# A change to a kernel

A Trainium2 kernel in raw Bass. Each change is traced through the code before it is run; then its result is given, and at the end why.

## The inputs

From the reference program:

~~~python
D_MODEL = 1024
BATCH = 1
SEQ = 256
DEPTH = 2
CHUNK = 64
RET_HEADS = 4
RET_DK = 128
RET_DV = 256
CA_HEADS = 8
CA_DH = 64
CA_LEFT_CHUNKS = 8
REL_CLIP = 256
DA_HEADS = 4
DA_DH = 64
Q_BLOCK = 128
FFN_HIDDEN = -(-8 * D_MODEL // (3 * 256)) * 256
ROPE_THETA = 10000.0
LN_EPS = 1e-5
NEG_INF = -1e30
DEEPNORM_ALPHA = (2.0 * DEPTH) ** 0.25
DEEPNORM_BETA = (8.0 * DEPTH) ** -0.25
N_BRANCHES = 3
RET_QK_W = RET_HEADS * RET_DK
RET_V_W = RET_HEADS * RET_DV
CA_W = CA_HEADS * CA_DH
DA_QK_W = 2 * DA_HEADS * DA_DH
DA_V_W = DA_HEADS * 2 * DA_DH
IN_WIDTHS = (RET_QK_W, RET_QK_W, RET_V_W, RET_V_W, CA_W, CA_W, CA_W, DA_QK_W, DA_QK_W, DA_V_W, N_BRANCHES * D_MODEL)
IN_IS_VALUE = (False, False, True, False, False, False, True, False, False, True, False)
IN_TOTAL = sum(IN_WIDTHS)
D_CONV = 256
CONV_GROUPS = 4
CONV_WIDTH = 3
D_GMLP = 256
GMLP_HEADS = 4
GMLP_HEAD_DIM = D_GMLP // GMLP_HEADS
GMLP_CHUNK = 128
HEAD_DIM = 64
NSA_HEADS = 8
NSA_KV_HEADS = 2
def setup_inputs(seed=0):
    out = dict(first_inputs(seed))
    for name, value in second_inputs(seed + 1).items():
        if name != "x":
            out[name + "_2"] = value
    return out
def setup_inputs(seed=0):
    import zlib
    import numpy as np
    out = dict(_drawn_inputs(seed))
    spreads = {}
    factors = {'ret_norm_g': 8.0,
     'ca_rel_bias': 8.0,
     'da_lambda_q1': 3.632,
     'da_norm_g': 8.0,
     'b_merge': 3.212,
     'ck_b1_2': 3.155}
    for name, (base, spread) in spreads.items():
        noise = np.random.default_rng([zlib.crc32(name.encode()), seed]).standard_normal(out[name].shape)
        drawn = base * np.exp(spread * noise) if base else spread * noise
        out[name] = __import__('jax').numpy.asarray(drawn.astype(out[name].dtype))
    for name, factor in factors.items():
        out[name] = (out[name] * factor).astype(out[name].dtype)
    return out
~~~

## The kernel

This version passes the check below. Parts that the changes do not touch are left out, as marked.

~~~python
from contextlib import ExitStack
import math
import numpy as np
import concourse.bass as bass
from concourse import mybir
from concourse.alu_op_type import AluOpType as ALU
F = mybir.dt.float32
R = mybir.dt.float32r
BF = mybir.dt.bfloat16
ACT = mybir.ActivationFunctionType
AX = mybir.AxisListType.X
DEPTH = 2
D = 1024
S = 256
FF = 2816
ALPHA = (2.0 * DEPTH) ** 0.25
EPS = 1e-5
# ... lines 18 to 20 left out
UNIT = 2048
SHARE1 = 0.4
SHARE2 = 1.4
PART = 1.44
NRAW = 3
NHL = 3
# ... lines 27 to 70 left out
class Signal:
    def __init__(self, sem, step, at):
        self.sem, self.step, self.at, self.count = sem, step, at, 0
    def up(self, *events):
        self.count += self.step
        for x in events:
            self.at[x] = self.sem, self.count
        return self.sem
    @property
    def now(self):
        return self.sem, self.count
class Counted:
    def then_inc(self, sem, n):
        return self
# ... lines 85 to 93 left out
    def wait_ge(self, sem, value):
        if self.e is not None and value > self.seen.get(sem, 0):
            self.seen[sem] = value
            self.e.wait_ge(sem, value)
# ... lines 98 to 127 left out
        self.full, self.free = ("full", ring.name, n), ("free", ring.name, n)
        self.before = before
# ... lines 130 to 133 left out
    def take(self):
        slot = self.order.pop(0)
        self.n += 1
        u = Use(self, slot, self.n, self.latest[slot])
        self.latest[slot] = u.free
        return u
# ... lines 140 to 148 left out
def mm3(e, out, l, r, start, stop):
    e.matmul(out, l[0], r[0], start=start, stop=False)
    e.matmul(out, l[0], r[1], start=False, stop=False)
    return e.matmul(out, l[1], r[0], start=False, stop=stop)
# ... lines 153 to 174 left out
    for _ in b if all_ else ():
# ... lines 176 to 199 left out
def chain(*gens):
    for g in gens:
        if callable(g):
            g = g() or ()
        yield from g
class Plan:
    def __init__(self, mem, I):
        self.m, self.I = mem, I
# ... lines 208 to 212 left out
        self.PB = Ring("PB", [m["psum"][:, i, :] for i in range(8)])
# ... lines 214 to 218 left out
        self.XT, self.O1, self.O2 = m["xt"], m["o1"], m["o2"]
        self.BT = m["gb"].rearrange("p a (b c) -> p (a b) c", c=S)
        self.xv = 0
        self.half = None
        self.flip = True
    def add(self, kind, *args):
        self.steps.append((kind, args))
    def new(self):
        self.ids += 1
        return self.ids
    def small(self, n):
# ... lines 230 to 259 left out
    def settled(self):
        out, k, low = [], 0, {}
        def begin():
            nonlocal k
            out.append(("load", (k, self.units[k][0])))
            out.append(("high", (k, self.units[k][1])))
            k += 1
            return k - 1
# ... lines 268 to 285 left out
    src = w[r0:r0 + kt * 128, c0:c0 + nc].rearrange("(k p) c -> p k c", p=128)
# ... lines 287 to 289 left out
def by_pair(a, k, c):
    return a.rearrange("p (k g c) -> p k g c", k=8, g=2)[:, k, c, :]
def xt_events(v, i=None):
    return [("xt", v, 1, 3)] if i is None else [("xt", v, i, 3)]
def script(P):
    m, I = P.m, P.I
    XT, O1, O2, X = P.XT, P.O1, P.O2, m["x"]
    PB, TH, TM, RT, ER, ET = P.PB, P.TH, P.TM, P.RT, P.ER, P.ET
    C = P.C
    add = P.add
# ... lines 300 to 302 left out
    def turn_split(src, nk, dst, k0, src_events, before, i, out, scale=1.0, taken=()):
        for g in range(0, nk, 4):
            n = min(4, nk - g)
            b = PB.take()
            d = [dst[:, z, k0 + g:k0 + g + n, i * 128:(i + 1) * 128] for z in (0, 1)]
            last = g + 4 >= nk
            add("turn_split", b, [src[:, (g + k) * 128:(g + k + 1) * 128] for k in range(n)], src_events, taken if last else (),
                d, before, out(g, n), scale)
            PB.give(b)
    def n_parts(w, r, c0, src, src_events, banks, first, last, after=()):
        segs, n = wk(w, r * 128, 4, c0, 512)
# ... lines 314 to 320 stand in the diff
    def in_halves(pieces, more=lambda: None):
        turn, affine = P.half
        P.half = None
        pieces(0, 0, (0, 1))
        more()
# ... lines 326 to 332 left out
        P.ahead = NHL
        P.tick()
        P.tick()
    def proj_n(w, c0, after=()):
        b = [PB.take(), PB.take()]
        v = P.xv
        if P.half:
            P.ahead = 1
            us = [P.unit(*wk(w, r * 128, 4, c0, 512)) for r in (0, 4)]
            def pieces(n, i, parts):
                for p in parts:
                    add("n_piece", us[n], b[i], XT, 4 * n, 2 * p, i, p, xt_i(v, i, 2 * n + p), n == 0 and p == 0, n == 1 and p == 1, i == 1 and p == 1)
# ... lines 345 to 353 stand in the diff
        banks = []
        for c in range(ncols):
            if c % 2 == 0:
                banks.append(PB.take())
            for k0 in range(0, nk, 4):
                last = c == ncols - 1 and k0 == nk - 4
# ... lines 360 to 363 left out
        P.res = banks
    def t_unit(*args):
        for _ in t_parts(*args):
            pass
        return P.res
    def t_proj(w, c0, nk=8, cols=256, src=None, src_events=None, after=()):
        segs, n = wk(w, 0, nk, c0, cols)
        if src is None:
            src, src_events = XT, xt_events(P.xv)
# ... lines 373 to 375 left out
    def first_units(two, more):
        P.ahead = 1
        v = P.xv
        us = [P.unit(segs, UNIT) for segs in two]
        bs = [PB.take() for _ in two]
        def pieces(n, i, parts):
            for p in [q for p in parts for q in (2 * p, 2 * p + 1)]:
                add("first_piece", us[n], bs[n], i, p, xt_i(v, i, p), p == 0 and i == 0, p == 3, i == 1 and p == 3)
# ... lines 384 to 390 stand in the diff
        def stats(i, between=lambda: None):
            add("ln_stats", i, acc[i], smalls[i], new)
            between()
            add("ln_norm", i, acc[i], smalls[i], new, ("x turned", v, i))
            PB.give(*acc[i])
        def turn(i):
            banks[i] = [PB.take() for _ in range(2)]
# ... lines 398 to 412 stand in the diff
        for t in tail[:3]:
            t()
# ... lines 415 to 436 stand in the diff
            P.ahead = NHL - c
# ... lines 438 to 444 stand in the diff
    def ffn(f, gate_up, down, scale, before, setup=iter(())):
        v = P.xv
        def up(j, b=None, n=False):
# ... lines 448 to 454 stand in the diff
            TH.give(th)
            if n:
                def turn():
                    tb = PB.take()
                    add("ffn_turn", tb, tm, h, free, ("ht", f, j))
                    PB.give(tb)
                    TM.give(tm)
                P.later(1, turn)
                return
            add("ffn_split", tm, h, free, ("ht", f, j))
            TM.give(tm)
        def dn_unit(d):
# ... lines 467 to 484 stand in the diff
            for i in range(2):
                for c in range(2):
                    dn(d, u, i, c)
            for j in (2 * d + 3, 2 * d + 4):
                up(j)
            next(setup, None)
        for _ in setup:
            pass
        up(21)
        us = [dn_unit(9)]
        P.ahead = 2
# ... lines 496 to 499 left out
        P.ahead = NHL
        return acc, [lambda d=d, c=c: dn(d, us[d - 9], 1, c) for d in (9, 10) for c in range(2)]
    def score_pair(q, k, js, i, bias, mask, rs, q_events):
        bs, ers = [PB.take() for _ in range(2)], [ER.take() for _ in range(2)]
        K = 128 * (i + 1)
# ... lines 505 to 510 left out
    def slots(tasks):
# ... lines 512 to 519 left out
    def weigh(er, er_event, heads, i, ob, first, v_of, odim, v_events, after=()):
        K, T = 128 * (i + 1), i + 1
# ... lines 522 to 524 left out
        P.flip = not P.flip
# ... lines 526 to 576 left out
        src = bass.AP(rb.tensor, l * 8 * 513 + 129, [[1, 128], [513, 8], [1, 256]])
# ... lines 578 to 589 left out
        o.update(bm=bm, bmh=bmh, nlam=nlam)
    def first(l, o, now, nxt):
        w_in = I["w_in"][l]
        q0, k0, q1, k1, v0, v1, sg, gn = (m[n] for n in ("q0", "k0", "q1", "k1", "v0", "v1", "sg", "gn"))
# ... lines 594 to 623 left out
        def merge(br, w_br, src, nk, src_events):
            bmh = o["bmh"]
            for u in range(4):
# ... lines 627 to 632 left out
                after = [("branch read", l, br)] if u == (3 if nk == 8 else 2) else []
# ... lines 634 to 666 left out
        def ca_attention():
            def K(hh, j):
                return k1[64 * hh:64 * hh + 64, j, :]
            def bias(js, hh, i):
# ... lines 671 to 698 left out
            tms = {}
# ... lines 700 to 707 left out
        def da_attention():
            def K(hh, j):
                return k0[64 * hh:64 * hh + 64, j, :]
            obs, tms = {}, {}
# ... lines 712 to 749 left out
        mix(chain(linear_b(), lambda: at.mark("B"), at.until("retention"), linear_c(), P.flush, lambda: at.mark("C"),
                  lambda: merge(0, I["w_branch_a"][l], O1, 8, [("o1 ret", l)]), lambda: at.mark("a"),
                  at.until("ca"), lambda: merge(1, I["w_branch_b"][l], O2, 4, [("o2 ca", l)]), at.until("da"),
                  lambda: merge(2, I["w_branch_c"][l], O1, 4, [("o1 da", l)])),
            chain(retention, lambda: at.mark("retention"), at.until("B"), ca_attention,
                  lambda: at.mark("ca"), at.until("C"), da_attention, lambda: at.mark("da")), SHARE1)
# ... lines 756 to 763 stand in the diff
        def gate_up(j):
            src = wf[:, :, :, j * 128:(j + 1) * 128]
            return [(lambda a, g=g: a.rearrange("p (k g c) -> p k g c", k=8, g=2)[:, :, g, :], src[:, :, g, :])
                    for g in range(2)]
        f = ("first", l)
        acc, tail = ffn(f, gate_up, I["w_ffn_out"][l], 1.0, ("branch read", l, 1), nxt)
        layer_norm(acc, o["bm"][:, 40:56], ("cols",) + o["tag"], tail)
    def swiglu(l, which, before, setup=iter(())):
        def gate_up(j):
            return [(lambda a, g=g: a.rearrange("p (k g c) -> p k g c", k=8, g=2)[:, :, g, :],
                     I[f"ffn{which}_{n}_2"][l][:, j * 128:(j + 1) * 128].rearrange("(k p) f -> p k f", p=128))
                    for g, n in enumerate(("gate", "up"))]
# ... lines 776 to 803 left out
        o.update(cols=cols, pet=pet)
    def second(l, o, nxt):
# ... lines 806 to 809 left out
        acc, tail = swiglu(l, 1, ("ht read", ("first", 1) if l == 0 else ("second", 0, 2), 10))
# ... lines 811 to 902 left out
        def gmlp(i):
            bk, zz = uv, sg[:, 0, :].rearrange("p (i c) -> p i c", i=2)
            t1, th = TM.take(), TH.take()
            st, mv, rs = P.small(6), P.small(2), P.small(1)
# ... lines 907 to 924 left out
        def nsa():
# ... lines 926 to 954 left out
            def task(i, bno, jp):
# ... lines 956 to 980 left out
                def end():
# ... lines 982 to 987 left out
            new, old = [], []
# ... lines 989 to 1013 left out
        for _ in proj_n(w_in, 768):
            pass
        uv = P.res
        early = weave([gmlp(0), gmlp(1), both()], 3)
        mix(chain(lin_cmp(), lin_k(), lin_gates(), lin_q(0)), early, 0.6, False)
        steps = nsa()
        mix(chain(lin_v(), lin_q(1), lin_conv()), steps, SHARE2, False)
# ... lines 1021 to 1035 stand in the diff
        P.o1_read = ("o1 read", "second", l)
        layer_norm(acc, cols[:, 28:44], cols_event, out_end(I["w_out_2"][l], acc, [[("o1 nsa", l, i)] for i in range(2)], P.o1_read))
        if l == DEPTH - 1:
            add("last_in", l)
        acc, tail = swiglu(l, 2, ("ht read", ("second", l, 1), 10), nxt)
        layer_norm(acc, cols[:, 44:60], cols_event, tail, final=l == DEPTH - 1)
    add("start")
    P.o1_read = None
# ... lines 1044 to 1056 left out
class Signals:
    def __init__(self, sems, at):
        self.matmul = Signal(sems["matmul"], 1, at)
        self.high = Signal(sems["high"], 1, at)
# ... lines 1061 to 1065 left out
        self.x, self.ident, self.const, self.gb, self.stage, self.gn, self.lv, self.pes, self.w2, self.w1, self.gw, self.out0, self.out1 = (
            Signal(sems[n], 16, at) for n in ("x", "ident", "const", "gb", "stage", "gn", "lv", "pes", "w2", "w1", "gw", "out0", "out1"))
# ... lines 1068 to 1073 left out
def sync_engine(e, P, steps, T, s, I, out_ap):
# ... lines 1075 to 1083 left out
        for view, src in segs:
# ... lines 1085 to 1088 left out
        for src, r0, r1 in loads:
            e.dma_start(m["stage"][r0:r1, :], src).then_inc(s.stage.up(("stage",) + tag), 16)
    def first_in(l, lv, src):
        gn = m["gn"]
        e.wait_ge(*T["gn read", "first", l - 1] if l else (None, 0))
        e.dma_start(gn[:, 0:256], I["ret_norm_g"][l].partition_broadcast(128)).then_inc(s.gn.up(), 16)
        e.dma_start(gn[:, 256:384], I["da_norm_g"][l].partition_broadcast(128)).then_inc(s.gn.up(("gn", "first", l)), 16)
# ... lines 1096 to 1099 left out
        e.dma_start(P.BT[:, :, :], src).then_inc(s.gb.up(("bias in", l)), 16)
    def second_in(l, gw):
# ... lines 1102 to 1106 left out
        e.wait_ge(*T["gn read", "second", l - 1] if l else T["gn read", "first", 1])
# ... lines 1108 to 1122 left out
    def ln_last(i, acc, small, v, x_before):
        for c in range(2):
            e.wait_ge(*T["last", i, c])
            out = s.out1 if i else s.out0
            e.dma_start(out_ap[0, i * 128:(i + 1) * 128, c * 512:(c + 1) * 512], m["x"][:, i, c * 512:(c + 1) * 512]).then_inc(out.up(("out", i)), 16)
    def end():
# ... lines 1129 to 1132 left out
def tensor_engine(e, P, steps, T, s):
    m = P.m
    XT, O1, O2 = P.XT, P.O1, P.O2
    ident, ai = P.C("ident"), m["ai"]
    done = s.matmul
    def hl(g, n):
        return m["hl"][:, g % NHL, 0, 0:n], m["hl"][:, g % NHL, 1, 0:n]
    def turn(b, blocks, *events):
        for k, x in enumerate(blocks):
            ins = e.transpose(b.ap[:, k * 128:(k + 1) * 128], x, ident)
        ins.then_inc(done.up(b.full, *events), 1)
# ... lines 1144 to 1155 left out
    def n_part(g, b, src, r, k0, i, src_events, first, last, after):
        hi, lo = (x.rearrange("p (k c) -> p k c", k=4) for x in hl(g, UNIT))
# ... lines 1158 to 1165 left out
        if k0:
            ins.then_inc(done.up(b.full, *((("used", g),) + tuple(after) if i else ())), 1)
    def n_piece(g, b, src, r, k0, i, half, x_event, first, last, used):
        hi, lo = (x.rearrange("p (k c) -> p k c", k=4) for x in hl(g, UNIT))
# ... lines 1170 to 1176 left out
        ins.then_inc(done.up(b.full, *([("used", g)] if used else [])), 1)
    def first_piece(g, b, i, p, x_event, first, last, used):
        hi, lo = (x.rearrange("p (k c) -> p k c", k=8) for x in hl(g, UNIT))
# ... lines 1180 to 1186 left out
        if last:
            ins.then_inc(done.up(b.full, *([("used", g)] if used else [])), 1)
    def t_part(g, n, nk, view, b, c, k0, last, src, src_events, after):
        hi, lo = hl(g, n)
# ... lines 1191 to 1198 left out
        if last or (c % 2 and k0 == nk - 4):
            ins.then_inc(done.up(b.full, *([("used", g)] + list(after) if last else [])), 1)
    def ln_turn(i, banks, v):
        X = m["x"]
        for q, b in enumerate(banks):
# ... lines 1204 to 1238 stand in the diff
        for x in events:
            e.wait_ge(*T[x])
        for n in range(2):
            for hh, b in enumerate(bs):
                if n == 0:
# ... lines 1244 to 1256 left out
    def values(ob, first, et, outs, v_events, after):
# ... lines 1258 to 1266 left out
        ins.then_inc(done.up(ob.full, et.free, *after), 1)
# ... lines 1268 to 1318 left out
    def gates(l, g, b, tm, x_events):
        hi, lo = (x.rearrange("p (k c) -> p k c", k=8) for x in hl(g, 192))
# ... lines 1321 to 1332 left out
    def kv_values(g, b, i, k0, x_events):
        hi, lo = (x.rearrange("p (k c) -> p k c", k=8) for x in hl(g, UNIT))
# ... lines 1335 to 1341 left out
        if i and k0:
            ins.then_inc(done.up(b.full, ("used", g)), 1)
    def gmlp_mix(l, i, b, zz, cols, cols_event):
        wt = m["wt"]
        e.wait_ge(*T[b.before])
        e.wait_ge(*T["gmlp v", l, i])
# ... lines 1348 to 1350 left out
        ins.then_inc(done.up(b.full, ("wt read", l), ("gmlp read", l)), 1)
# ... lines 1352 to 1376 left out
def scalar_engine(e, P, steps, T, s):
    m = P.m
    X, XT = m["x"], P.XT
    done = s.act
    def masks():
        e.wait_ge(*T["ident"])
        e.activation(m["ai"], P.C("ident"), ACT.Copy).then_inc(done.up("ai"), 1)
    def high(k, n):
        e.wait_ge(*T["raw", k])
        e.wait_ge(*T["used", k - NHL] if k >= NHL else (None, 0))
        e.activation(m["hl"][:, k % NHL, 0, 0:n], m["raw"][:, k % NRAW, 0:n], ACT.Copy).then_inc(s.high.up(("high", k)), 1)
    def turn_split(b, blocks, events, taken, dst, before, out, scale):
# ... lines 1389 to 1393 left out
        src = b.ap[:, 0:n].rearrange("p (a c) -> p a c", a=a)
        e.activation(dst[0], src, ACT.Copy, scale=scale).then_inc(done.up(("split high", b.full)), 1)
    def turn_copy(b, blocks, events, taken, dst, before, out, scale):
# ... lines 1397 to 1400 left out
        e.activation(dst, b.ap[:, 0:n * 128].rearrange("p (k t) -> p k t", k=n), ACT.Copy, scale=scale).then_inc(done.up(b.free, *out), 1)
    def copy(b, src, dst, scale, before, out):
# ... lines 1403 to 1405 left out
        e.activation(dst, src, ACT.Copy, scale=scale).then_inc(done.up(b.free, *out), 1)
    def silu_gate(l, b, th, tm, dst, before, out):
        e.wait_ge(*T[b.full])
        e.wait_ge(*T[th.before])
        e.activation(th.ap, b.ap, ACT.Tanh, scale=0.5).then_inc(done.up(th.full), 1)
    def ln_norm(i, acc, small, v, x_before):
        st, mv, rs, nb = small
        e.wait_ge(*T["nb", v, i])
        e.wait_ge(*T[x_before])
# ... lines 1415 to 1442 stand in the diff
            ga = b.ap.rearrange("p (i g c) -> p i g c", i=2, g=2)[:, :, 0, :]
            tha = tha.rearrange("p (i c) -> p i c", i=2)
        e.wait_ge(*T[b.full])
        e.wait_ge(*T[th.before])
        e.activation(tha, ga, ACT.Tanh, scale=0.5).then_inc(done.up(th.full), 1)
    def ffn_turn(tb, tm, h, before, out):
        e.wait_ge(*T[tb.full])
        e.wait_ge(*T[before])
        e.activation(h[:, 0], tb.ap[:, 0:256], ACT.Copy).then_inc(done.up(("high",) + out), 1)
    def ffn_split(tm, h, before, out):
        e.wait_ge(*T[tm.full])
        e.wait_ge(*T[before])
        e.activation(h[:, 0], tm.ap[:, 0:256], ACT.Copy).then_inc(done.up(("high",) + out), 1)
    def soft(b, n, K, nm, er, rs):
# ... lines 1457 to 1461 left out
    def weigh(tb, blocks, er, er_event, et, flip):
        if flip:
# ... lines 1464 to 1466 left out
            e.activation(et.ap[:, 0:w], tb.ap[:, 0:w], ACT.Copy).then_inc(done.up(et.full, tb.free), 1)
# ... lines 1468 to 1474 left out
    def merge_split(l, u, mt, dst):
        e.wait_ge(*T["merged", l, u])
        e.wait_ge(*T["branch read", l, 2])
        e.activation(dst[0], mt.rearrange("p (c t) -> p c t", c=2), ACT.Copy, scale=0.5 / ALPHA).then_inc(done.up(("merge high", l, u)), 1)
    def ret_values(l, h, ob, er, v0, tm, ss, rs, sg):
        e.wait_ge(*T[ob.full])
        e.wait_ge(*T[tm.before])
        for i in range(2):
            if i:
                e.wait_ge(*done.now)
            e.activation(tm.ap[:, 0:256], ob.ap[:, i * 256:(i + 1) * 256], ACT.Square, accum_out=ss[:, i:i + 1]).then_inc(
                done.up(("ret squares", l, h)), 1)
    def da_norm(l, ob, ss, rs, tm):
        e.wait_ge(*T[ob.full])
        e.wait_ge(*T[tm.before])
        for j in range(4):
            if j:
                e.wait_ge(*done.now)
# ... lines 1493 to 1503 left out
    def cmp_tanh(l, xyz, yr):
        e.wait_ge(*T["cmp cubic", l])
        e.activation(xyz[2], xyz[1], ACT.Tanh, scale=GS).then_inc(done.up(("cmp tanh", l)), 1)
    def cmp_out(l, ob, vb, y, yr, kcs):
        e.wait_ge(*T[ob.full])
        e.activation(kcs, ob.ap[:, 0:15], ACT.Copy, scale=0.5).then_inc(done.up(("kcs", l), ob.free), 1)
    def gates(l, g, b, tm, x_events):
        e.wait_ge(*T[b.full])
        e.wait_ge(*T[tm.before])
        e.activation(tm.ap[0:24, 0:256], b.ap[0:24, 0:256], ACT.Tanh, scale=0.5).then_inc(done.up(tm.full, b.free), 1)
    def conv(l, bb, bcg, hs, yt, cols, cols_event, dst, before):
        e.wait_ge(*T["conv", l])
        e.wait_ge(*T[before])
        e.activation(dst[0], yt.ap.rearrange("p (c t) -> p c t", c=2), ACT.Copy, scale=1.0 / ALPHA).then_inc(done.up(("conv high", l)), 1)
    def gmlp_cubic(l, i, b, t1):
        e.wait_ge(*T[b.full])
        e.wait_ge(*T[t1.before])
        e.activation(t1.ap, b.ap, ACT.Square).then_inc(done.up(("gmlp square", l, i)), 1)
    def gmlp_tanh(l, i, b, t1, th):
        e.wait_ge(*T["gmlp cubic", l, i])
        e.wait_ge(*T[th.before])
        e.activation(th.ap, t1.ap, ACT.Tanh, scale=GS).then_inc(done.up(), 1)
        e.wait_ge(*done.now)
        e.activation(t1.ap, b.ap, ACT.Copy, scale=0.5).then_inc(done.up(("gmlp tanh", l, i), b.free), 1)
    def cmp_exp(l, i, er, mx):
        e.wait_ge(*T["cmp shifted", l, i])
        e.activation(er.ap[:, 0:120], er.ap[:, 0:120], ACT.Exp).then_inc(done.up(("cmp exp", l, i)), 1)
    def cmp_turn(l, i, er, tb, et):
        e.wait_ge(*T[tb.full])
# ... lines 1533 to 1539 stand in the diff
def pool_engine(e, P, steps, T, s):
    done = s.pool
    def inverse_root(dst, src, scale, eps, n, event):
        e.tensor_scalar(src, src, scale, eps, ALU.mult, ALU.add).then_inc(done.up(), 1)
        e.wait_ge(*T["mhalf"])
# ... lines 1545 to 1555 stand in the diff
    def da_norm(l, ob, ss, rs, tm):
        e.wait_ge(*T["da squares", ob.n])
        inverse_root(rs, ss, 1.0 / 128, EPS, 4, ("da rs", ob.n))
    def gmlp_gelu(l, i, zz, t1, th, st, mv, rs, before):
        e.wait_ge(*T["gmlp mv", l, i])
        inverse_root(rs, mv[:, 1:2], 1.0, EPS, 1, ("gmlp rs", l, i))
    run(steps, dict(ln_stats=ln_stats, ln_last=ln_last, ret_values=ret_values, da_norm=da_norm, gmlp_gelu=gmlp_gelu))
def vector_engine(e, P, steps, T, s):
    m = P.m
    X, XT, C = m["x"], P.XT, P.C
    done = s.vec
    gn = m["gn"]
    def start():
        e.memset(m["mhalf"][:, :], -0.5).then_inc(done.up("mhalf"), 1)
# ... lines 1570 to 1576 left out
    def low(k, n, h, parts):
        hi, lo = m["hl"][:, k % NHL, 0, 0:n], m["hl"][:, k % NHL, 1, 0:n]
        c = slice(h * n // parts, (h + 1) * n // parts)
        e.wait_ge(*T["high", k])
        e.tensor_tensor(lo[:, c], m["raw"][:, k % NRAW, 0:n][:, c], hi[:, c].bitcast(F), ALU.subtract).then_inc(
            s.low.up(("low", k), *([("low", k, h)] if parts == 2 else [("low", k, 0), ("low", k, 1)])), 1)
    def turn_split(b, blocks, events, taken, dst, before, out, scale):
        n = len(blocks) * 128
        src = b.ap[:, 0:n].rearrange("p (a c) -> p a c", a=dst[0].shape[1])
        e.wait_ge(*T["split high", b.full])
        low_part(dst, src, scale).then_inc(done.up(b.free, *out), 1)
# ... lines 1588 to 1591 left out
    def rotate(b, i, nh, dh, t1, t2):
# ... lines 1593 to 1603 left out
        e.wait_ge(*done.now)
        e.tensor_tensor(t1.ap, t1.ap, t2.ap, ALU.add).then_inc(done.up(t1.full, t2.free), 1)
    def silu_gate(l, b, th, tm, dst, before, out):
# ... lines 1607 to 1609 left out
        e.wait_ge(*done.now)
        e.wait_ge(*T["gn half", l])
        e.wait_ge(*T[before])
        e.tensor_tensor(dst.rearrange("p (h d) -> p h d", h=2), tm.ap.rearrange("p (h d) -> p h d", h=2), bc(gn[:, 0:256], 1, 2),
                        ALU.mult).then_inc(done.up(tm.free, out), 1)
    def bn(acc, small, event):
        st, mv = small[0:2]
        for c in range(2):
# ... lines 1618 to 1624 stand in the diff
        st, mv, rs, nb = small
        e.wait_ge(*T["rs", v, i])
        e.scalar_tensor_tensor(nb, mv[:, 0:1], -1.0, rs, ALU.mult, ALU.mult).then_inc(done.up(("nb", v, i)), 1)
        e.wait_ge(*T[x_before])
        e.tensor_scalar(X[:, i, 512:1024], acc[1].ap, mv[:, 0:1], rs, ALU.subtract, ALU.mult).then_inc(
# ... lines 1630 to 1648 stand in the diff
        bn(acc, small, ("mv", v, i))
        e.wait_ge(*done.now)
        e.wait_ge(*T["last gb"])
        e.wait_ge(*T[x_before])
        for c in range(2):
            e.scalar_tensor_tensor(X[:, i, c * 512:(c + 1) * 512], acc[c].ap, mv[:, 0:1], gb[:, 0, c * 512:(c + 1) * 512], ALU.subtract,
                                   ALU.mult).then_inc(done.up(), 1)
        e.wait_ge(*T["rs", v, i])
        e.wait_ge(*done.now)
        for c in range(2):
            x = X[:, i, c * 512:(c + 1) * 512]
            e.scalar_tensor_tensor(x, x, rs, gb[:, 1, c * 512:(c + 1) * 512], ALU.mult, ALU.add).then_inc(done.up(("last", i, c)), 1)
    def ffn_gate(b, th, tm, n, scale):
        ga, up, tha, tma = b.ap[:, 0:256], b.ap[:, 256:512], th.ap[:, 0:256], tm.ap[:, 0:256]
# ... lines 1663 to 1668 left out
        e.wait_ge(*done.now)
        e.scalar_tensor_tensor(tma, tma, scale, up, ALU.mult, ALU.mult).then_inc(done.up(tm.full, b.free), 1)
    def ffn_turn(tb, tm, h, before, out):
        e.wait_ge(*T[("high",) + out])
        e.tensor_tensor(h[:, 1], tb.ap[:, 0:256], h[:, 0].bitcast(F), ALU.subtract).then_inc(done.up(out, tb.free), 1)
    def ffn_split(tm, h, before, out):
        e.wait_ge(*T[("high",) + out])
        e.tensor_tensor(h[:, 1], tm.ap[:, 0:256], h[:, 0].bitcast(F), ALU.subtract).then_inc(done.up(out, tm.free), 1)
    def soft(b, n, K, nm, er, rs):
# ... lines 1678 to 1699 left out
    def ca_norm(ob, rs, rc, tm):
        e.wait_ge(*T[ob.full])
        e.reciprocal(rc, rs).then_inc(done.up(), 1)
        e.wait_ge(*done.now)
# ... lines 1704 to 1706 left out
    def da_mix(l, e0, e1, KK, rs, rc, nlam, out):
# ... lines 1708 to 1711 left out
        e.wait_ge(*done.now)
        e.tensor_scalar(rc[:, 2:4], rc[:, 2:4], nlam, None, ALU.mult).then_inc(done.up(), 1)
        e.wait_ge(*done.now)
# ... lines 1715 to 1717 left out
        e.wait_ge(*done.now)
# ... lines 1719 to 1721 left out
    def da_norm(l, ob, ss, rs, tm):
# ... lines 1723 to 1726 left out
        e.wait_ge(*done.now)
        e.tensor_tensor(tv, tv, bc(gn[:, 256:384], 1, 4), ALU.mult).then_inc(done.up(tm.full, ("gn read", "first", l)), 1)
    def merge(l, br, u, mt, th, bb):
# ... lines 1730 to 1811 left out
    def conv(l, bb, bcg, hs, yt, cols, cols_event, dst, before):
# ... lines 1813 to 1828 left out
        e.tensor_tensor(yt.ap, yt.ap, bb.ap, ALU.mult).then_inc(done.up(("conv", l), bb.free), 1)
# ... lines 1830 to 1881 left out
        rs, rc = rss
# ... lines 1883 to 1901 left out
    run(steps, dict(start=start, masks=masks, low=low, turn_split=turn_split, rotate=rotate, silu_gate=silu_gate, ln_stats=ln_stats,
                    ln_norm=ln_norm, ln_affine=ln_affine, ln_affine2=ln_affine2, ln_last=ln_last, ffn_gate=ffn_gate, ffn_turn=ffn_turn,
                    ffn_split=ffn_split, soft=soft, weigh=weigh, ret_scores=ret_scores, ret_values=ret_values, ca_norm=ca_norm,
# ... lines 1905 to 1916 left out
            "o1": sb("o1", [128, 2, 8, S], R), "o2": sb("o2", [128, 2, 4, S], R), "gb": sb("gb", [128, 2, D]),
            "th": sb("th", [128, 2, 512]), "tm": sb("tm", [128, 5, 512]), "rt": sb("rt", [128, 2, 512]), "er": sb("er", [128, 5, 512]),
            "ai": sb("ai", [128, 128], R), "et": sb("et", [128, 4, 512]), "mhalf": sb("mhalf", [128, 8]), "small": sb("small", [128, 1340]),
# ... lines 1920 to 1937 left out
        P = Plan(m, I)
        script(P)
        steps = P.settled()
        T = Events()
# ... lines 1942 to 1947 left out
        T.counting = False
# ... lines 1949 to 1976 left out
~~~

## The check

Each version is built for the chip and then run in the instruction-level simulator with its race detector on. The run must end, and the outputs must be finite and agree with the reference within bounds. A version can fail by a data race, a semaphore race, a deadlock, NaN or inf, wrong values, a read of memory that it has not written, or a refusal by the build. The simulator fills memory that was never written with NaN and refuses most reads of bytes that still belong to an earlier tile. The race detector takes semaphore waits and drains, with what follows from them, as order. Queue order serves between TensorE's matmuls and transposes, except in the row-tile case below; on another engine it does not order a compute instruction's write after an earlier compute instruction's read, whatever the distance. It also counts as data races, when nothing orders them, two engines on one PSUM bank and 32-partition quadrant, reads included; two matmuls from different row tiles of one tiling mode into one bank and quadrant; and two Pool instructions in which different Q7 cores both read or both write the same 16 partitions, the cores being counted from each operand's start partition. A wait on an engine's compute instruction covers its earlier compute instructions. Most reads of SBUF or PSUM bytes last written under another tensor's name are refused, padding included.

## Change 1, to the kernel above

~~~diff
--- before.py
+++ after.py
@@ -314,7 +314,7 @@
         g = P.unit(segs, n)
         for i in range(2):
             for k0 in (0, 2):
-                add("n_part", g, banks[i], src, r + k0, k0, i, src_events if i == k0 == 0 else (), first and k0 == 0, last and k0 == 2, after)
+                add("n_part", g, banks[i], src, r + k0, k0, i, src_events if i == k0 == 0 else (), first[i] and k0 == 0, last and k0 == 2, after)
                 if i == 0 or k0 == 0:
                     yield PART
         P.tick()
@@ -345,9 +345,9 @@
             in_halves(pieces)
             P.res = b
             return
-        yield from n_parts(w, 0, c0, XT, xt_events(v), b, True, False)
+        yield from n_parts(w, 0, c0, XT, xt_events(v), b, (True, True), False)
         yield PART
-        yield from n_parts(w, 4, c0, XT, xt_events(v), b, False, True, after)
+        yield from n_parts(w, 4, c0, XT, xt_events(v), b, (False, False), True, after)
         P.res = b
     def t_parts(src, src_events, nk, view, segs, n, ncols, after=()):
         g = P.unit(segs, n)
@@ -384,7 +384,11 @@
         in_halves(pieces, more)
         return bs
     def layer_norm(acc, gb, gb_event, tail, final=False):
-        v, P.xv = P.xv, P.xv + 1
+        v = P.xv
+        def rest():
+            for c in range(2):
+                add("residual", acc[1][c], 1, c, [], False, [("xt read", v, 1)] if c else [])
+        P.xv += 1
         new = P.xv
         banks = [None, None]
         smalls = [(P.small(12), P.small(2), P.small(1), P.small(1)) for _ in range(2)]
@@ -398,15 +402,16 @@
             add("ln_turn", i, banks[i], new)
         def affine(i, between=lambda: None):
             tms = [TM.take() for _ in range(2)]
-            add("ln_affine", i, banks[i], tms, gb, gb_event, new, ("xt read", v))
+            add("ln_affine", i, banks[i], tms, gb, gb_event, new, ("xt read", v, i))
             between()
-            add("ln_affine2", i, tms, new)
+            add("ln_affine2", i, banks[i], tms, gb, new)
             PB.give(*banks[i])
             TM.give(*tms)
         if final:
             add("ln_last", 0, acc[0], smalls[0], new, ("x turned", v, 0))
             for t in tail:
                 t()
+            rest()
             add("ln_last", 1, acc[1], smalls[1], new, ("x turned", v, 1))
             return
         stats(0)
@@ -415,22 +420,22 @@
         low = P.prep_next()
         turn(0)
         tail[3]()
+        rest()
         affine(0, lambda: low(2))
         stats(1, lambda: low(2))
         P.half = (lambda: turn(1), lambda: affine(1))
-    def residual(b, i, c, events, after=()):
-        add("residual", b, i, c, events, after)
-    def out_begin():
+    def residual(acc, i):
         v = P.xv
-        acc = [[PB.take(), PB.take()] for _ in range(2)]
-        for i in range(2):
-            for c in range(2):
-                residual(acc[i][c], i, c, xt_events(v), [("xt read", v)] if i and c else [])
-        return acc
+        for c in range(2):
+            add("residual", acc[i][c], i, c, xt_events(v), i == 0, [("xt read", v, i)] if c else [])
+            yield 0.9
     def out_part(w, acc, src_events):
         for c in range(2):
-            for _ in n_parts(w, 0, c * 512, O1, src_events, [acc[0][c], acc[1][c]], False, False):
-                pass
+            yield from n_parts(w, 0, c * 512, O1, src_events, [acc[0][c], acc[1][c]], (False, True), False)
+            yield PART
+    def out_begin(acc):
+        for i in range(2):
+            acc.append([PB.take(), PB.take()])
     def out_end(w, acc, src_events, o1_read):
         us = []
         for c in range(2):
@@ -438,7 +443,8 @@
             us.append(P.unit(*wk(w, 512, 4, c * 512, 512)))
         def part(c, i, ks):
             end = i == 1 and ks[-1] == 3
-            add("out_piece", us[c], acc[i][c], i, ks, src_events[i], [("used", us[c])] * end + [o1_read] * (end and c == 1))
+            last = i == 0 and ks[-1] == 3
+            add("out_piece", us[c], acc[i][c], i, ks, src_events[i], last, [("used", us[c])] * end + [o1_read] * (end and c == 1))
         for c in range(2):
             part(c, 0, (0, 1, 2, 3))
         return [lambda c=c, ks=ks: part(c, 1, ks) for c in range(2) for ks in ((0, 1), (2, 3))]
@@ -448,7 +454,7 @@
             h = O2[:, :, j % 4, :]
             free = before if j < 4 else ("ht read", f, (j - 4) // 2)
             if b is None:
-                b, = t_unit(XT, xt_events(v), 8, by_pair, gate_up(j), UNIT, 2, [("xt read", v)] if j == 21 else [])
+                b, = t_unit(XT, xt_events(v), 8, by_pair, gate_up(j), UNIT, 2, [("xt read", v, 0)] if j == 21 else [])
             th, tm = TH.take(), TM.take()
             add("ffn_gate", b, th, tm, n, 0.5 * scale / ALPHA)
             PB.give(b)
@@ -467,18 +473,18 @@
             return P.unit(*wk(down, d * 256, 2, 0, 1024))
         def dn(d, u, i, c):
             end = i == 1 and c == 1
-            add("ffn_down", u, acc[i][c], i, c, [(2 * d + k) % 4 for k in range(2)], [("ht", f, 2 * d), ("ht", f, 2 * d + 1)], d == 10,
+            add("ffn_down", u, acc[i][c], i, c, [(2 * d + k) % 4 for k in range(2)], [("ht", f, 2 * d), ("ht", f, 2 * d + 1)], i == 1 and d == 0, i == 0 and d == 10,
                 [("used", u), ("ht read", f, d)] if end else [])
             if end:
                 P.tick()
         acc = []
-        def begin(i):
+        def begin():
             acc.append([PB.take(), PB.take()])
             for c in range(2):
-                residual(acc[i][c], i, c, [("xt", v, i, 2 * c + 1)])
-        for j, b in enumerate(first_units([gate_up(0), gate_up(1)], lambda: begin(0))):
+                add("residual", acc[0][c], 0, c, [("xt", v, 0, 2 * c + 1)], True, [])
+        for j, b in enumerate(first_units([gate_up(0), gate_up(1)], begin)):
             up(j, b, True)
-        begin(1)
+        acc.append([PB.take(), PB.take()])
         up(2)
         for d in range(9):
             u = dn_unit(d)
@@ -756,8 +762,10 @@
         for u in range(4):
             mt = sg.rearrange("p a b -> p (a b)")[:, u * 512:(u + 1) * 512]
             add("merge_split", l, u, mt, [O1[:, z, 2 * u:2 * u + 2, :] for z in (0, 1)])
-        acc = out_begin()
-        out_part(I["w_out"][l], acc, [("merge split", l)])
+        acc = []
+        out_begin(acc)
+        for _ in chain(residual(acc, 0), out_part(I["w_out"][l], acc, [("merge split", l)])):
+            pass
         P.o1_read = ("o1 read", "first", l)
         layer_norm(acc, o["bm"][:, 24:40], ("cols",) + o["tag"], out_end(I["w_out"][l], acc, [[("merge split", l)]] * 2, P.o1_read))
         wf = I["w_ffn_in"][l].rearrange("(k p) (g f) -> p k g f", p=128, g=2)
@@ -1021,15 +1029,11 @@
         while "turned" not in at:
             next(steps)
         P.flush()
-        acc = [[], []]
+        acc = []
         def lin_out():
-            for i in range(2):
-                for c in range(2):
-                    acc[i].append(PB.take())
-                    residual(acc[i][c], i, c, xt_events(P.xv), [("xt read", P.xv)] if i and c else [])
-                    yield 0.9
-            for c in range(2):
-                yield from n_parts(I["w_out_2"][l], 0, c * 512, O1, [("o1 conv", l), ("o1 gmlp", l)], [acc[0][c], acc[1][c]], False, False)
+            out_begin(acc)
+            yield from residual(acc, 0)
+            yield from out_part(I["w_out_2"][l], acc, [("o1 conv", l), ("o1 gmlp", l)])
         mix(lin_out(), steps, 0.45)
         for _ in finish(1):
             pass
@@ -1204,35 +1208,39 @@
             e.wait_ge(*T[b.before])
             e.wait_ge(*T["xn", v, i, q])
             turn(b, [X[:, i, (4 * q + k) * 128:(4 * q + k + 1) * 128] for k in range(4)], ("x turned", v, i))
-    def residual(b, i, c, events, after):
-        e.wait_ge(*T[b.before])
+    def residual(b, i, c, events, first, after):
+        if first:
+            e.wait_ge(*T[b.before])
         e.wait_ge(*T["ai"])
         for x in events:
             e.wait_ge(*T[x])
         for k in range(4):
             for z in (0, 1):
-                ins = e.matmul(b.ap[:, k * 128:(k + 1) * 128], XT[:, z, 4 * c + k, i * 128:(i + 1) * 128], ai, start=k == 0 and z == 0, stop=False)
-        ins.then_inc(done.up(*after), 1)
-    def out_piece(g, b, i, ks, src_events, events):
+                ins = e.matmul(b.ap[:, k * 128:(k + 1) * 128], XT[:, z, 4 * c + k, i * 128:(i + 1) * 128], ai, start=first and k == 0 and z == 0,
+                               stop=not first and k == 3 and z == 1)
+        ins.then_inc(done.up(b.full, *after), 1)
+    def out_piece(g, b, i, ks, src_events, last, events):
         hi, lo = (x.rearrange("p (k c) -> p k c", k=4) for x in hl(g, UNIT))
         e.wait_ge(*T["low", g])
         for x in src_events:
             e.wait_ge(*T[x])
         for k in ks:
-            ins = mm3(e, b.ap, [O1[:, z, 4 + k, i * 128:(i + 1) * 128] for z in (0, 1)], [hi[:, k, :], lo[:, k, :]], False, k == 3)
+            ins = mm3(e, b.ap, [O1[:, z, 4 + k, i * 128:(i + 1) * 128] for z in (0, 1)], [hi[:, k, :], lo[:, k, :]], False, last and k == 3)
         ins.then_inc(done.up(b.full, *events), 1)
     def ffn_turn(tb, tm, h, before, out):
         e.wait_ge(*T[tb.before])
         e.wait_ge(*T[tm.full])
         turn(tb, [tm.ap[:, i * 128:(i + 1) * 128] for i in (0, 1)], tm.free)
-    def ffn_down(g, b, i, c, slots, h_events, last, events):
+    def ffn_down(g, b, i, c, slots, h_events, first, last, events):
         hi, lo = (x.rearrange("p (k c) -> p k c", k=2) for x in hl(g, UNIT))
         e.wait_ge(*T["low", g])
+        if first:
+            e.wait_ge(*T[b.before])
         for x in h_events:
             e.wait_ge(*T[x])
         for k in range(2):
             ins = mm3(e, b.ap, [O2[:, z, slots[k], i * 128:(i + 1) * 128] for z in (0, 1)],
-                      [hi[:, k, c * 512:(c + 1) * 512], lo[:, k, c * 512:(c + 1) * 512]], False, last and k == 1)
+                      [hi[:, k, c * 512:(c + 1) * 512], lo[:, k, c * 512:(c + 1) * 512]], first and k == 0, last and k == 1)
         ins.then_inc(done.up(b.full, *events), 1)
     def score_pair(bs, qs, ks, bias, mask, i, events):
         K = 128 * (i + 1)
@@ -1415,28 +1423,14 @@
         e.activation(X[:, i, 0:512], acc[0].ap, ACT.Identity, bias=nb, scale=rs).then_inc(done.up(("xn", v, i, 0), acc[0].free), 1)
     def ln_affine(i, banks, tms, gb, gb_event, v, before):
         e.wait_ge(*T[gb_event])
-        e.wait_ge(*T[tms[1].before])
-        def affine(c):
-            for k in range(2 * (c % 2), 2 * (c % 2) + 2):
-                kk = 4 + k
-                ins = e.activation(tms[1].ap[:, k * 128:(k + 1) * 128], banks[1].ap[:, k * 128:(k + 1) * 128], ACT.Identity,
-                                   bias=gb[:, 8 + kk:9 + kk], scale=gb[:, kk:kk + 1])
-            ins.then_inc(done.up(("affine", v, i, c), *([banks[1].free] if c == 3 else [])), 1)
-        e.wait_ge(*T[banks[1].full])
-        affine(2)
-        e.wait_ge(*T["affine", v, i, 0])
-        e.wait_ge(*T[before])
-        split(i, tms, v, 0)
-        affine(3)
-        e.wait_ge(*T["affine", v, i, 1])
-        split(i, tms, v, 1)
-    def split(i, tms, v, c):
-        f = tms[c // 2].ap[:, 256 * (c % 2):256 * (c % 2) + 256].rearrange("p (k t) -> p k t", k=2)
-        e.activation(XT[:, 0, 2 * c:2 * c + 2, i * 128:(i + 1) * 128], f, ACT.Copy).then_inc(done.up(("xt high", v, i, c)), 1)
-    def ln_affine2(i, tms, v):
-        for c in (2, 3):
-            e.wait_ge(*T["affine", v, i, c])
-            split(i, tms, v, c)
+        for c in range(4):
+            b = banks[c // 2]
+            e.wait_ge(*T[b.full])
+            e.wait_ge(*T[before])
+            for k in (2 * c, 2 * c + 1):
+                ins = e.activation(XT[:, 0, k, i * 128:(i + 1) * 128], b.ap[:, (k % 4) * 128:(k % 4 + 1) * 128], ACT.Identity,
+                                   bias=gb[:, 8 + k:9 + k], scale=gb[:, k:k + 1])
+            ins.then_inc(done.up(("xt high", v, i, c)), 1)
     def ffn_gate(b, th, tm, n, scale):
         ga, tha = b.ap[:, 0:256], th.ap[:, 0:256]
         if n:
@@ -1533,7 +1527,7 @@
         e.wait_ge(*T[et.before])
         e.activation(et.ap[0:120, 0:128], tb.ap[0:120, 0:128], ACT.Copy).then_inc(done.up(et.full, tb.free), 1)
     run(steps, dict(masks=masks, high=high, turn_split=turn_split, turn_copy=turn_copy, copy=copy, silu_gate=silu_gate, ln_norm=ln_norm,
-                    ln_affine=ln_affine, ln_affine2=ln_affine2, ffn_gate=ffn_gate, ffn_turn=ffn_turn, ffn_split=ffn_split, soft=soft,
+                    ln_affine=ln_affine, ffn_gate=ffn_gate, ffn_turn=ffn_turn, ffn_split=ffn_split, soft=soft,
                     weigh=weigh, merge_gate=merge_gate, merge_split=merge_split, ret_values=ret_values, da_norm=da_norm,
                     first_lambda=first_lambda, cmp_hidden=cmp_hidden, cmp_tanh=cmp_tanh, cmp_out=cmp_out, gates=gates, conv=conv,
                     gmlp_cubic=gmlp_cubic, gmlp_tanh=gmlp_tanh, cmp_exp=cmp_exp, cmp_turn=cmp_turn))
@@ -1545,11 +1539,12 @@
         e.wait_ge(*done.now)
         e.tensor_tensor(dst, src, P.m["mhalf"][:, 0:n], ALU.pow).then_inc(done.up(event), 1)
     def ln_stats(i, acc, small, v):
+        e.wait_ge(*T["mhalf"])
         e.wait_ge(*T["mv", v, i])
-        inverse_root(small[2], small[1][:, 1:2], 1.0, EPS / ALPHA ** 2, 1, ("rs", v, i))
+        e.tensor_tensor(small[2], small[1][:, 1:2], P.m["mhalf"][:, 0:1], ALU.pow).then_inc(done.up(("rs", v, i)), 1)
     def ln_last(i, acc, small, v, x_before):
         e.wait_ge(*T["mv", v, i])
-        inverse_root(small[2], small[1][:, 1:2], 1.0, EPS / ALPHA ** 2, 1, ("rs", v, i))
+        e.tensor_tensor(small[2], small[1][:, 1:2], P.m["mhalf"][:, 0:1], ALU.pow).then_inc(done.up(("rs", v, i)), 1)
     def ret_values(l, h, ob, er, v0, tm, ss, rs, sg):
         e.wait_ge(*T["ret squares", l, h])
         inverse_root(rs, ss, 1.0 / 256, EPS, 2, ("ret rs", l, h))
@@ -1618,7 +1613,9 @@
             e.wait_ge(*T[acc[c].full])
             e.bn_stats(st[:, 6 * c:6 * c + 6], acc[c].ap).then_inc(done.up(), 1)
         e.wait_ge(*done.now)
-        e.bn_aggr(mv, st).then_inc(done.up(event), 1)
+        e.bn_aggr(mv, st).then_inc(done.up(), 1)
+        e.wait_ge(*done.now)
+        e.tensor_scalar(mv[:, 1:2], mv[:, 1:2], EPS / ALPHA ** 2, None, ALU.add).then_inc(done.up(event), 1)
     def ln_stats(i, acc, small, v):
         bn(acc, small, ("mv", v, i))
     def ln_norm(i, acc, small, v, x_before):
@@ -1630,19 +1627,25 @@
             done.up(("xn", v, i, 1), acc[1].free), 1)
     def ln_affine(i, banks, tms, gb, gb_event, v, before):
         e.wait_ge(*T[gb_event])
-        e.wait_ge(*T[tms[0].before])
-        e.wait_ge(*T[banks[0].full])
         for c in range(2):
-            for k in (2 * c, 2 * c + 1):
-                ins = e.tensor_scalar(tms[0].ap[:, k * 128:(k + 1) * 128], banks[0].ap[:, k * 128:(k + 1) * 128], gb[:, k:k + 1], gb[:, 8 + k:9 + k],
-                                      ALU.mult, ALU.add)
-            ins.then_inc(done.up(("affine", v, i, c), *([banks[0].free] if c else [])), 1)
-    def ln_affine2(i, tms, v):
-        for c in range(4):
-            f = tms[c // 2].ap[:, 256 * (c % 2):256 * (c % 2) + 256].rearrange("p (k t) -> p k t", k=2)
-            hi, lo = (XT[:, z, 2 * c:2 * c + 2, i * 128:(i + 1) * 128] for z in (0, 1))
-            e.wait_ge(*T["xt high", v, i, c])
-            e.tensor_tensor(lo, f, hi.bitcast(F), ALU.subtract).then_inc(done.up(("xt", v, i, c), *([tms[c // 2].free] if c % 2 else [])), 1)
+            affine(i, banks, tms, gb, v, c)
+    def affine(i, banks, tms, gb, v, c):
+        b, tm = banks[c // 2], tms[c // 2]
+        e.wait_ge(*T[tm.before])
+        e.wait_ge(*T[b.full])
+        for k in (2 * (c % 2), 2 * (c % 2) + 1):
+            kk = 4 * (c // 2) + k
+            ins = e.tensor_scalar(tm.ap[:, k * 128:(k + 1) * 128], b.ap[:, k * 128:(k + 1) * 128], gb[:, kk:kk + 1], gb[:, 8 + kk:9 + kk],
+                                  ALU.mult, ALU.add)
+        ins.then_inc(done.up(), 1)
+        e.wait_ge(*done.now)
+        e.wait_ge(*T["xt high", v, i, c])
+        hi, lo = (XT[:, z, 2 * c:2 * c + 2, i * 128:(i + 1) * 128] for z in (0, 1))
+        e.tensor_tensor(lo, tm.ap[:, 256 * (c % 2):256 * (c % 2) + 256].rearrange("p (k t) -> p k t", k=2), hi.bitcast(F), ALU.subtract).then_inc(
+            done.up(("xt", v, i, c), *([tm.free, b.free] if c % 2 else [])), 1)
+    def ln_affine2(i, banks, tms, gb, v):
+        for c in (2, 3):
+            affine(i, banks, tms, gb, v, c)
     def ln_last(i, acc, small, v, x_before):
         mv, rs = small[1:3]
         gb = m["gb"]
~~~

### Trace

1. The hunks, in order.
- `n_parts`: the start flag becomes `first[i]`, one per bank.
- `proj_n`: passes `(True, True)` and `(False, False)`.
- `layer_norm`: new `rest()` adds the residual of token half 1 after the tail; `ln_affine` waits `("xt read", v, i)`; `ln_affine2` gets `banks` and `gb`.
- `residual`, `out_part` and `out_begin` are rebuilt; `out_part` starts banks with `(False, True)`.
- `out_end`: stop flag `last` only for i = 0.
- `ffn`: `up(21)` raises `("xt read", v, 0)`; `ffn_down` gets `first` (i = 1, d = 0) and `last` (i = 0, d = 10); `begin` does the residual for i = 0 only.
- `first` and `lin_out`: use the new generators.
- TensorE `residual`, `out_piece`, `ffn_down`: new start and stop flags, a `b.before` wait under `first`, and `residual` raises `b.full`.
- ScalarE `ln_affine`: reads all four quarters from PSUM `banks[0]` and `banks[1]` and writes the high part of XT directly; its `ln_affine2` goes.
- Pool `ln_stats`, `ln_last`: only the `pow`; VectorE `bn` adds the epsilon to `mv[:, 1:2]`.
- VectorE `affine`: reads the same banks into `tms`, subtracts the high part, raises `tm.free` and `b.free`.

2. Start flags, attention output path. For `acc[0][c]` the first write is `residual` with `first=True`: it waits `T[b.before]` and starts at k = 0, z = 0. The start clears the bits of the whole bank. The writes at k = 1..3, z = 0 find clear bits and overwrite, and z = 1 adds. `n_parts` follows with `first[0] = False` and adds over 512 columns whose bits are now set. For `acc[1][c]`, `first[1] and k0 == 0` starts the bank with a 512-wide write. Whether `n_part` waits `b.before` under `first` lies in lines 1158 to 1165, left out. `out_piece` adds r = 4..7, and `rest()` adds the residual with `start=False` and stop at k = 3, z = 1. Each bank gets one start, on its first matmul.

3. Start flags, FFN path. `begin` starts `acc[0][c]`. For `acc[1][c]`, `dn(0, u, 1, c)` has `first=True`, waits `T[b.before]`, and `mm3` starts only at k = 0. Trips d = 1..8 add. The tail adds d = 9 and 10 for c = 0, 1, then `rest()` adds the residual. Is the residual placed after the start? `rest()` follows `tail[3]()` in both branches, so it comes after every `dn` on the PE queue. The Trainium skill, "PSUM — Partial Sum Buffer", states that matmuls start and complete in program order.

4. Does `bn` read `acc[1]` before the residual lands? `rest()` raises `b.full` on each bank. It is added before `stats(1, ...)` and before `ln_last` for i = 1. `e.wait_ge(*T[acc[c].full])` therefore points at the residual's increment, provided `T` yields the latest count; the `Events` class is left out. `acc[0].full` is last raised by `out_piece` or by `ffn_down` at d = 10.

5. XT overwrite against XT reads. ScalarE writes XT for half i after `T[before]` = `("xt read", v, i)`. For i = 1 the event is raised by `rest()` at c = 1, the last PE read of XT version v. For i = 0 on the output path it is raised by `residual(acc, 0)` at c = 1. Later PE steps read O1, or XT columns 128:256 in `rest()`, which are disjoint from columns 0:128. On the FFN path `up(21)` raises it, and of XT only columns 128:256 are read afterwards. VectorE's `lo` write waits `("xt high", v, i, c)`, which follows ScalarE's wait on `before`, so it is covered. `rest()` has no events, but earlier PE steps waited `xt_events(v)` = `("xt", v, 1, 3)`. That is VectorE's last write of version v, and in a version that a layer norm writes each high write precedes it through the `xt high` waits.

6. Epsilon move. `bn` waits `done.now` between `bn_aggr` and the add, and the add raises `("mv", v, i)`. Pool reads `mv[:, 1:2]` after that event. `ln_last` on Pool lost the `mhalf` wait, but every earlier Pool `ln_stats` waited on it and stands before it on the same queue. VectorE `ln_norm` reads only `mv[:, 0:1]`, after `T["rs", v, i]`. The value is (var + EPS/ALPHA²)^-0.5, as the removed `inverse_root` call computed. This hunk is ordered and numerically equal.

7. Indices of the new affine. ScalarE: c = 0 gives k = 0, 1 and bank 0 columns 0:256; c = 1 gives k = 2, 3 and bank 0 columns 256:512; c = 3 gives k = 6, 7 and bank 1 columns 256:512. The scale is `gb[:, k]` and the bias `gb[:, 8 + k]`. VectorE: c = 3 gives k = 2, 3 and kk = 6, 7, the same columns and constants. The low part is f − hi with hi read as written, so hi + lo reproduces f. ScalarE writing float32r to SBUF from a PSUM source is a PSUM read and an SBUF write, both open to that engine.

8. PSUM readers of `banks[0]`. Before the change VectorE alone read bank 0 and ScalarE alone read bank 1. Now both read both. Are they ordered? For c = 0, ScalarE waits `gb_event`, `T[b.full]` and `T[before]`, then reads `b.ap[:, 0:128]` and `b.ap[:, 128:256]`. VectorE waits `gb_event`, `T[tm.before]` and `T[b.full]`, then runs `e.tensor_scalar(..., b.ap[:, k * 128:(k + 1) * 128], ...)` on the same bank, all 128 partitions. Its wait `T["xt high", v, i, c]` comes only after those reads. ScalarE's `ln_affine` holds no wait on any VectorE event of this step. `tm.before` belongs to an earlier use of the slot and cannot follow ScalarE's present reads. No edge joins the two read sets in either direction.

9. The other trips. VectorE at c = 1 follows `xt high` 0, but ScalarE's c = 1 reads of bank 0 are still unordered with it. At c = 2 and c = 3 the same pairing occurs on bank 1. The Trainium skill, "PSUM — Partial Sum Buffer", counts a ScalarE read with a VectorE read on one bank and quadrant as a collision, even at disjoint columns, and the check's detector counts it likewise.

10. Freeing and waits in a cycle. `b.free` is raised at odd c after `xt high` c, so both engines have finished with the bank. ScalarE's wait on `("xt read", v, 1)` needs `rest()`, whose own wait is only on `ai`, behind what stands before it on the PE queue. VectorE waits on ScalarE, never the reverse inside this step. No cycle shows in the printed lines, and the slot takes per layer norm are unchanged.

11. Weighing. The XT ordering, but for the left-out body of `t_part`, and the epsilon move close on printed lines, and so do the flags but for the left-out body of `n_part`. The unordered ScalarE and VectorE reads of `banks[0]` in step 8 exist on every schedule, since the detector judges by waits. They are met at the first `affine(0)`, in the first layer norm of layer 0. A fault hidden in the left-out `n_part` lines is only possible. The forecast is a data race, a PSUM bank conflict between two engines.

Verdict before the run: it fails with a data race (chance of passing: 3 in 100).

### Result

The version failed with a data race.

~~~text
PsumBankConflict: PSUM bank conflict (core 0): Activation READ(ps) and the earlier DVE READ(ps) both use PSUM bank 4, partitions 0-31, and nothing orders them: the earlier instruction is DVE instruction #217 and engine Activation is only synchronized with DVE instructions through #214.
Prior Instruction I-16111 : DVE TensorScalarPtr out=[dt.float32@tm_set+640:[[2560, 128], [1, 128]]] in=[dt.float32@ps_set+2176:[[4096, 128], [1, 128]], dt.float32@small_set+25:[[1340, 128], [1, 1]], dt.float32@small_set+33:[[1340, 128], [1, 1]]] op0=AluOpType.mult reverse0=False op1=AluOpType.add reverse1=False apply_transpose=False is_tensor_scalar_addr=False is_scalar_tensor_tensor=False is_tensor_tensor_scan=False negate_second_output=False  update:S[s_vec]++1
Current Instruction I-19149 : ACT Activation wait:S[s_matmul]>=149 out=[dt.float32r@xt_set:[[4096, 128], [1, 128]]] in=[dt.float32@ps_set+2048:[[4096, 128], [1, 128]], dt.float32@small_set+32:[[1340, 128], [1, 1]], dt.float32@small_set+24:[[1340, 128], [1, 1]], 0] func=ActivationFunctionType.Identity 
~~~

## Trying a fix

Steps 8 and 9 found it. DVE #217 reads `ps_set+2176`, bank 4, at k = 1; Activation reads `ps_set+2048` there, synchronized with DVE only through #214. VectorE must start each bank after ScalarE's second quarter of it: the wait moves up and becomes `c | 1`.

~~~diff
--- before.py
+++ after.py
@@ -1632,4 +1632,5 @@
     def affine(i, banks, tms, gb, v, c):
         b, tm = banks[c // 2], tms[c // 2]
+        e.wait_ge(*T["xt high", v, i, c | 1])
         e.wait_ge(*T[tm.before])
         e.wait_ge(*T[b.full])
@@ -1640,5 +1641,4 @@
         ins.then_inc(done.up(), 1)
         e.wait_ge(*done.now)
-        e.wait_ge(*T["xt high", v, i, c])
         hi, lo = (XT[:, z, 2 * c:2 * c + 2, i * 128:(i + 1) * 128] for z in (0, 1))
         e.tensor_tensor(lo, tm.ap[:, 256 * (c % 2):256 * (c % 2) + 256].rearrange("p (k t) -> p k t", k=2), hi.bitcast(F), ALU.subtract).then_inc(
~~~

ScalarE raises `("xt high", v, i, 1)` after its last read of bank 0 and the event for c = 3 after bank 1, so every VectorE read of a bank follows both ScalarE quarters. Since c | 1 is at least c, the high part is also written before the subtraction. ScalarE's printed `ln_affine` waits on nothing that this VectorE step raises, so no cycle appears. The remaining risk is a second fault in the rebuilt accumulation or residual order, hidden until now. Chance of passing: 85 in 100.

The patched version passed the check.

The run confirms that the simulator reports no conflict once VectorE waits for `("xt high", v, i, c | 1)`; the patched version was not run on a chip. The patch cures the fault and keeps ScalarE's direct write of XT. It gives up the overlap of VectorE's reads of a bank with ScalarE's reads of it, which the rule forbids anyway; the first subtraction of each bank, which reads only SBUF, now also follows ScalarE's second quarter; bank 0 on VectorE may still overlap bank 1 on ScalarE.

## Why change 1 failed

The rule goes by bank and 32-partition quadrant, reads included; it comes from the check and from the Trainium skill, "PSUM — Partial Sum Buffer". Before the change each bank had one reader in this step, VectorE for `banks[0]` and ScalarE for `banks[1]`, and `split` took the high part from `tms` in SBUF.

A run on a chip would go wrong where the reads overlap in time (not run): the skill reports `PSUM_COLLISION` for ScalarE-read with VectorE-read, at disjoint columns too, and mostly wrong data for the colliding readers.

The trace in hindsight. Step 8 decided it, and its statement that the `xt high` wait comes only after VectorE's reads also points at the line to move. Step 2 rested on the left-out body of `n_part` for the `b.before` wait, and step 4 on the left-out `Events` class. The patched version keeps the new start flags, `rest()`, the per-half `("xt read", v, i)` events and the epsilon move, and it passed, so the simulator settles those doubts. The bank 1 conflict of step 9 was not reached in the failing run; in the patched version the wait at c = 2 for the event of c = 3 orders it.

To carry over. When a change lets a second engine read a matmul or transpose result straight from PSUM, list every engine's reads and writes per bank and quadrant: a wait by both engines on the same producer event does not order them with each other, and the rule counts even two readers of disjoint columns.
